# A change to a kernel

A Trainium2 kernel in Tile. Each change is traced through the code before it is run; then its result is given, and at the end why.

## The inputs

From the reference program:

~~~python
D_MODEL = 1024
BATCH = 1
SEQ = 1024
DEPTH = 2
N_A = max(1, DEPTH // 2)
N_B = DEPTH - N_A
D_RNN = 1280
RNN_BLOCKS = 10
RNN_BW = D_RNN // RNN_BLOCKS
CONV_WIDTH = 4
LRU_C = 8.0
N_HEADS = 8
QK_NOPE = 128
QK_ROPE = 64
V_DIM = 128
KV_RANK = 256
Q_RANK = 384
ROPE_THETA = 10000.0
Q_BLOCK = 128
ATTN_SCALE = (QK_NOPE + QK_ROPE) ** -0.5
EPS = 1e-6
kernel_name = "yoco_rglru_mla_hybrid"
_drawn_inputs = setup_inputs
def setup_inputs(seed: int = 0) -> dict:
    key = jax.random.key(seed)
    ks = jax.random.split(key, 24)
    f32 = jnp.float32
    nrm = lambda k, shape, fan_in: jax.random.normal(k, shape, f32) * (fan_in ** -0.5)
    gain = lambda k, shape: 1.0 + 0.02 * jax.random.normal(k, shape, f32)
    small = lambda k, shape: 0.01 * jax.random.normal(k, shape, f32)
    u = jax.random.uniform(ks[8], (N_A, D_RNN), f32, 0.9, 0.999)
    a0 = u ** (1.0 / LRU_C)
    lam = jnp.log(a0) - jnp.log1p(-a0)
    return {
        "x": jax.random.normal(ks[0], (BATCH, SEQ, D_MODEL), f32),
        "norm_a": gain(ks[1], (N_A, D_MODEL)),
        "w_in_a": nrm(ks[2], (N_A, D_MODEL, 2 * D_RNN), D_MODEL),
        "conv_w": nrm(ks[3], (N_A, CONV_WIDTH, D_RNN), CONV_WIDTH),
        "conv_b": small(ks[4], (N_A, D_RNN)),
        "w_rg": nrm(ks[5], (N_A, RNN_BLOCKS, RNN_BW, RNN_BW), RNN_BW),
        "b_rg": small(ks[6], (N_A, D_RNN)),
        "w_ig": nrm(ks[7], (N_A, RNN_BLOCKS, RNN_BW, RNN_BW), RNN_BW),
        "b_ig": small(ks[9], (N_A, D_RNN)),
        "lru_lambda": lam,
        "w_out_a": nrm(ks[10], (N_A, D_RNN, D_MODEL), D_RNN),
        "norm_kv": gain(ks[11], (D_MODEL,)),
        "w_dkv": nrm(ks[12], (D_MODEL, KV_RANK + QK_ROPE), D_MODEL),
        "kv_norm": gain(ks[13], (KV_RANK,)),
        "w_uk": nrm(ks[14], (KV_RANK, N_HEADS, QK_NOPE), KV_RANK),
        "w_uv": nrm(ks[15], (KV_RANK, N_HEADS, V_DIM), KV_RANK),
        "norm_b": gain(ks[16], (N_B, D_MODEL)),
        "w_in_b": nrm(ks[17], (N_B, D_MODEL, Q_RANK + N_HEADS * V_DIM), D_MODEL),
        "q_norm": gain(ks[18], (N_B, Q_RANK)),
        "w_uq": nrm(ks[19], (N_B, Q_RANK, N_HEADS, QK_NOPE + QK_ROPE), Q_RANK),
        "w_out_b": nrm(ks[20], (N_B, N_HEADS * V_DIM, D_MODEL), N_HEADS * V_DIM),
        "final_norm": gain(ks[21], (D_MODEL,)),
    }
def setup_inputs(seed=0):
    import zlib
    import numpy as np
    out = dict(_drawn_inputs(seed))
    spreads = {}
    factors = {'norm_a': 5.453,
     'b_rg': 8.0,
     'b_ig': 8.0,
     'norm_kv': 8.0,
     'kv_norm': 8.0,
     'norm_b': 8.0,
     'q_norm': 8.0,
     'final_norm': 2.748}
    for name, (base, spread) in spreads.items():
        noise = np.random.default_rng([zlib.crc32(name.encode()), seed]).standard_normal(out[name].shape)
        drawn = base * np.exp(spread * noise) if base else spread * noise
        out[name] = __import__('jax').numpy.asarray(drawn.astype(out[name].dtype))
    for name, factor in factors.items():
        out[name] = (out[name] * factor).astype(out[name].dtype)
    return out
~~~

## The kernel

This version passes the check below.

~~~python
from contextlib import ExitStack
import numpy as np
import concourse.bass as bass
import concourse.tile as tile
from concourse import mybir
from concourse.masks import make_identity
F32 = mybir.dt.float32
F32R = mybir.dt.float32r
AF = mybir.ActivationFunctionType
ALU = mybir.AluOpType
AX = mybir.AxisListType
PSUM = bass.MemoryType.PSUM
DRAM = bass.MemoryType.DRAM
S = 1024
D = 1024
NKT = 8
NCT = 10
NH = 8
EPS = 1e-6
SCALE = 192 ** -0.5
NEG = -1e30
P = 128
NPAGES = 37
HW = 512
NA, CW, CB, BR, BI, LAM, NKV, KVN, NB, QN, FN, NVEC = 0, 8, 48, 58, 68, 78, 88, 96, 98, 106, 109, 117
def trunk(tc, xT, wina, vecs, wgate, wouta, winc, wuk, wuv, wuq, wuqr, woutb, rope, outT, dbg=None):
    nc = tc.nc
    V, A, T, G = nc.vector, nc.scalar, nc.tensor, nc.gpsimd
    dbg = dbg or {}
    es = ExitStack()
    con = es.enter_context(tc.tile_pool(name="con", bufs=1))
    pgs = es.enter_context(tc.tile_pool(name="pgs", bufs=NPAGES))
    wp = es.enter_context(tc.tile_pool(name="wp", bufs=4))
    dp = es.enter_context(tc.tile_pool(name="dp", bufs=1, space=DRAM))
    uid = [0]
    def nm(s):
        uid[0] += 1
        return f"{s}_{uid[0]}"
    def page(dt=F32R):
        return pgs.tile([P, S], dt, tag="pg", name=nm("pg"))
    def f(ap):
        return ap.bitcast(F32)
    def hl(src, hi, lo):
        A.activation(out=hi, in_=src, func=AF.Copy)
        V.tensor_tensor(out=lo, in0=src, in1=f(hi), op=ALU.subtract)
    def wload(src, n, gain=None, tag="w", pool=wp, rb=2):
        raw = pool.tile([P, n], F32, tag=tag + "r", bufs=rb, name=nm("wr"))
        hi = pool.tile([P, n], F32R, tag=tag + "h", name=nm("wh"))
        lo = pool.tile([P, n], F32R, tag=tag + "l", name=nm("wl"))
        nc.sync.dma_start(out=raw, in_=src)
        if gain is not None:
            k = n // P
            r3 = raw.rearrange("p (k m) -> p k m", m=P)
            V.tensor_tensor(out=r3, in0=r3, in1=gain.unsqueeze(2).to_broadcast([P, k, P]), op=ALU.mult)
        hl(raw, hi, lo)
        return hi, lo
    def wtile(src, nk, gain=None, step=4):
        ks = []
        for k0 in range(0, nk, step):
            k1 = min(nk, k0 + step)
            hi, lo = wload(src[:, k0 * P:k1 * P], (k1 - k0) * P, None if gain is None else gain[:, k0:k1])
            for k in range(k1 - k0):
                ks.append((hi[:, k * P:(k + 1) * P], lo[:, k * P:(k + 1) * P]))
        return ks
    def mm3(ps, w, r, first, last):
        T.matmul(out=ps, lhsT=w[0], rhs=r[0], start=first, stop=False)
        T.matmul(out=ps, lhsT=w[0], rhs=r[1], start=False, stop=False)
        T.matmul(out=ps, lhsT=w[1], rhs=r[0], start=False, stop=last)
    def mmt(ps, ws, rs, sl):
        n = len(ws)
        for k in range(n):
            mm3(ps, ws[k], (rs[k][0][:, sl], rs[k][1][:, sl]), k == 0, k == n - 1)
    def hs(h):
        return slice(h * HW, (h + 1) * HW)
    vec = con.tile([P, NVEC], F32, name="vec")
    nc.sync.dma_start(out=vec, in_=vecs)
    eps = con.tile([P, 1], F32, name="eps")
    V.memset(eps, EPS)
    tiny = con.tile([P, 1], F32, name="tiny")
    V.memset(tiny, 1e-30)
    onesd = con.tile([P, P], F32, name="onesd")
    V.memset(onesd, 1.0)
    def rstd(acc_half, out, ps, inv, t1, t2):
        T.matmul(out=ps, lhsT=onesd, rhs=acc_half, start=True, stop=True)
        A.activation(out=t1, in_=ps, func=AF.Abs_reciprocal_sqrt, scale=inv, bias=eps)
        V.tensor_tensor(out=t2, in0=t1, in1=t1, op=ALU.mult)
        V.tensor_scalar(out=out, in0=ps, scalar1=inv, scalar2=EPS, op0=ALU.mult, op1=ALU.add)
        V.tensor_tensor(out=t2, in0=t2, in1=out, op=ALU.mult)
        V.tensor_scalar(out=t2, in0=t2, scalar1=-0.5, scalar2=1.5, op0=ALU.mult, op1=ALU.add)
        V.tensor_tensor(out=out, in0=t1, in1=t2, op=ALU.mult)
    ident = con.tile([P, P], F32, name="ident")
    make_identity(nc, ident)
    mask = con.tile([P, P], F32, name="mask")
    G.memset(mask, 0.0)
    G.affine_select(out=mask, in_=mask, compare_op=ALU.is_ge, fill=NEG, base=0, pattern=[[-1, P]], channel_multiplier=1)
    pr_ = ExitStack()
    rbp = pr_.enter_context(tc.tile_pool(name="rbp", bufs=1))
    pa = ExitStack()
    ta = pa.enter_context(tc.tile_pool(name="ta", bufs=2))
    pp = ExitStack()
    psp = pp.enter_context(tc.tile_pool(name="psp", bufs=8, space=PSUM))
    def tt(dt=F32):
        return ta.tile([P, HW], dt, tag="t", bufs=11, name=nm("t"))
    def pst():
        return psp.tile([P, HW], F32, tag="ps", name=nm("ps"))
    spc = con.tile([P, 2, NCT], F32, name="spc")
    lam = vec[:, LAM:LAM + NCT]
    def softplus():
        tl_ = [con.tile([P, NCT], F32, name=f"sp{i}") for i in range(5)]
        ti = con.tile([P, NCT], mybir.dt.int32, name="spi")
        y, n, fr, p_, q = tl_
        V.tensor_scalar(out=y, in0=lam, scalar1=-1.0, scalar2=None, op0=ALU.mult)
        V.tensor_tensor(out=y, in0=y, in1=lam, op=ALU.min)
        V.tensor_scalar(out=y, in0=y, scalar1=-87.0, scalar2=None, op0=ALU.max)
        V.tensor_scalar(out=n, in0=y, scalar1=1.4426950408889634, scalar2=None, op0=ALU.mult)
        V.tensor_copy(out=ti, in_=n)
        V.tensor_copy(out=n, in_=ti)
        V.scalar_tensor_tensor(out=fr, in0=n, scalar=-0.693359375, in1=y, op0=ALU.mult, op1=ALU.add)
        V.scalar_tensor_tensor(out=fr, in0=n, scalar=2.12194440e-4, in1=fr, op0=ALU.mult, op1=ALU.add)
        c = 1.0
        cs = []
        for k in range(1, 13):
            c /= k
            cs.append(c)
        V.tensor_scalar(out=p_, in0=fr, scalar1=cs[-1], scalar2=None, op0=ALU.mult)
        for k in range(len(cs) - 2, -1, -1):
            V.scalar_tensor_tensor(out=p_, in0=p_, scalar=cs[k], in1=fr, op0=ALU.add, op1=ALU.mult)
        V.tensor_scalar(out=n, in0=n, scalar1=127.0, scalar2=8388608.0, op0=ALU.add, op1=ALU.mult)
        V.tensor_copy(out=ti, in_=n)
        V.scalar_tensor_tensor(out=y, in0=p_, scalar=1.0, in1=ti.bitcast(F32), op0=ALU.add, op1=ALU.mult)
        V.tensor_scalar(out=n, in0=y, scalar1=2.0, scalar2=None, op0=ALU.add)
        V.reciprocal(out=fr, in_=n)
        V.tensor_tensor(out=fr, in0=fr, in1=y, op=ALU.mult)
        V.tensor_tensor(out=q, in0=fr, in1=fr, op=ALU.mult)
        V.tensor_scalar(out=p_, in0=q, scalar1=1.0 / 19, scalar2=None, op0=ALU.mult)
        for k in (17, 15, 13, 11, 9, 7, 5, 3):
            V.scalar_tensor_tensor(out=p_, in0=p_, scalar=1.0 / k, in1=q, op0=ALU.add, op1=ALU.mult)
        V.scalar_tensor_tensor(out=p_, in0=p_, scalar=1.0, in1=fr, op0=ALU.add, op1=ALU.mult)
        V.tensor_scalar(out=n, in0=lam, scalar1=-1.0, scalar2=0.0, op0=ALU.mult, op1=ALU.max)
        V.scalar_tensor_tensor(out=n, in0=p_, scalar=2.0, in1=n, op0=ALU.mult, op1=ALU.add)
        for i, s in enumerate((-8.0, 8.0)):
            V.tensor_scalar(out=spc[:, i, :], in0=n, scalar1=s, scalar2=None, op0=ALU.mult)
    accp = rbp.tile([P, S], F32, tag="rb", bufs=1, name="accp")
    wx = wtile(wina[0], NKT)
    xs, xrs = [], []
    for k in range(NKT):
        xr = page(F32)
        nc.sync.dma_start(out=xr, in_=xT[:, k, :])
        xrs.append(xr)
        if k == 1:
            wg = wtile(wina[NCT], NKT)
    for k in range(NKT):
        g = vec[:, NA + k:NA + k + 1]
        xh, xl = page(), page()
        A.activation(out=xh, in_=xrs[k], func=AF.Copy, scale=g)
        V.scalar_tensor_tensor(out=xl, in0=xrs[k], scalar=g, in1=f(xh), op0=ALU.mult, op1=ALU.subtract)
        xs.append((xh, xl))
    ps0 = [pst() for _ in range(4)]
    for k in range(NKT):
        for i in range(4):
            mm3(ps0[i], (wx, wg)[i // 2][k], (xs[k][0][:, hs(i % 2)], xs[k][1][:, hs(i % 2)]), k == 0, k == NKT - 1)
    for k in range(NKT):
        if k == 0:
            A.activation(out=accp, in_=xrs[k], func=AF.Square)
        else:
            A.activation(out=xrs[k], in_=xrs[k], func=AF.Square)
            V.tensor_tensor(out=accp, in0=accp, in1=xrs[k], op=ALU.add)
    rb = accp
    for h in range(2):
        t1, t2 = tt(), tt()
        rstd(accp[:, hs(h)], rb[:, hs(h)], pst(), 1.0 / D, t1, t2)
    softplus()
    ys = []
    w_next = None
    for ct in range(NCT):
        rgh, rgl = wload(wgate[ct], 2 * P, tag="s", pool=ta, rb=1)
        if ct:
            wg = wtile(wina[NCT + ct], NKT)
            ps = [pst(), pst()]
            for h in range(2):
                mmt(ps[h], wx, xs, hs(h))
        else:
            ps = ps0[:2]
        cwv = [vec[:, CW + NCT * j + ct:CW + NCT * j + ct + 1] for j in range(4)]
        cbv = vec[:, CB + ct:CB + ct + 1]
        xcs = []
        xb_prev = None
        for h in range(2):
            xb = ta.tile([P, 3 + HW], F32, tag="xb", name=nm("xb"))
            if h == 0:
                V.memset(xb[:, 0:3], 0.0)
            else:
                V.tensor_copy(out=xb[:, 0:3], in_=xb_prev[:, HW:HW + 3])
            V.tensor_tensor(out=xb[:, 3:], in0=ps[h], in1=rb[:, hs(h)], op=ALU.mult)
            xb_prev = xb
            xc = tt()
            A.activation(out=xc, in_=xb[:, 3:], func=AF.Identity, scale=cwv[3], bias=cbv)
            for j in (2, 1, 0):
                V.scalar_tensor_tensor(out=xc, in0=xb[:, j:j + HW], scalar=cwv[j], in1=xc, op0=ALU.mult, op1=ALU.add)
            xch = tt(F32R)
            xcl = tt(F32R)
            hl(xc, xch, xcl)
            xcs.append((xc, xch, xcl))
        if ct + 1 < NCT:
            wx = wtile(wina[ct + 1], NKT)
        gt = page(F32)
        for h in range(2):
            if ct:
                pg = pst()
                mmt(pg, wg, xs, hs(h))
            else:
                pg = ps0[2 + h]
            gf = gt[:, hs(h)]
            V.tensor_tensor(out=gf, in0=pg, in1=rb[:, hs(h)], op=ALU.mult)
            A.activation(out=gf, in_=gf, func=AF.Silu)
        st = []
        for h in range(2):
            xc, xch, xcl = xcs[h]
            pr, pi = pst(), pst()
            mm3(pr, (rgh[:, 0:P], rgl[:, 0:P]), (xch, xcl), True, True)
            mm3(pi, (rgh[:, P:], rgl[:, P:]), (xch, xcl), True, True)
            thr, thi = tt(), tt()
            A.activation(out=thr, in_=pr, func=AF.Sigmoid, bias=vec[:, BR + ct:BR + ct + 1])
            A.activation(out=thi, in_=pi, func=AF.Sigmoid, bias=vec[:, BI + ct:BI + ct + 1])
            V.tensor_tensor(out=xc, in0=xc, in1=thi, op=ALU.mult)
            st.append((xc, thr))
        av = []
        for h in range(2):
            xc, thr = st[h]
            th, a_ = tt(), tt()
            A.activation(out=th, in_=thr, func=AF.Tanh, scale=spc[:, 1, ct:ct + 1])
            A.activation(out=a_, in_=thr, func=AF.Exp, scale=spc[:, 0, ct:ct + 1])
            A.activation(out=thr, in_=a_, func=AF.Square)
            V.scalar_tensor_tensor(out=thr, in0=thr, scalar=1.0, in1=th, op0=ALU.add, op1=ALU.mult)
            av.append(a_)
        yh, yl = page(), page()
        for h in range(2):
            b_, thr = st[h]
            A.activation(out=thr, in_=thr, func=AF.Sqrt, bias=tiny)
            V.tensor_tensor(out=b_, in0=b_, in1=thr, op=ALU.mult)
            V.tensor_tensor_scan(out=b_, data0=av[h], data1=b_, initial=0.0 if h == 0 else st[0][0][:, HW - 1:HW],
                                 op0=ALU.mult, op1=ALU.add)
            gf = gt[:, hs(h)]
            V.tensor_tensor(out=gf, in0=gf, in1=b_, op=ALU.mult)
            hl(gf, yh[:, hs(h)], yl[:, hs(h)])
        ys.append((yh, yl))
    if 'y' in dbg:
        for ct in range(NCT):
            nc.sync.dma_start(out=dbg['y'][ct, 0], in_=f(ys[ct][0]))
            nc.sync.dma_start(out=dbg['y'][ct, 1], in_=f(ys[ct][1]))
    x1d = dp.tile([NKT, P, S], F32, name="x1d")
    xs1 = [(page(), page()) for _ in range(NKT)]
    acc1 = rbp.tile([P, S], F32, tag="rb", bufs=1, name="acc1")
    wo = wtile(wouta[0], NCT)
    for dt in range(NKT):
        wc, wo = wo, wtile(wouta[dt + 1], NCT) if dt + 1 < NKT else None
        for h in range(2):
            po = pst()
            mmt(po, wc, ys, hs(h))
            xr = ta.tile([P, HW], F32, tag="xb", name=nm("xr"))
            nc.sync.dma_start(out=xr, in_=xT[:, dt, hs(h)])
            x1 = tt()
            V.tensor_tensor(out=x1, in0=po, in1=xr, op=ALU.add)
            hl(x1, xs1[dt][0][:, hs(h)], xs1[dt][1][:, hs(h)])
            nc.sync.dma_start(out=x1d[dt, :, hs(h)], in_=x1)
            if dt == 0:
                A.activation(out=acc1[:, hs(h)], in_=x1, func=AF.Square)
            else:
                sq = tt()
                A.activation(out=sq, in_=x1, func=AF.Square)
                V.tensor_tensor(out=acc1[:, hs(h)], in0=acc1[:, hs(h)], in1=sq, op=ALU.add)
    if 'x1' in dbg:
        for k in range(NKT):
            nc.sync.dma_start(out=dbg['x1'][k, 0], in_=f(xs1[k][0]))
            nc.sync.dma_start(out=dbg['x1'][k, 1], in_=f(xs1[k][1]))
    pa.close()
    pc = ExitStack()
    tcp = pc.enter_context(tc.tile_pool(name="tcp", bufs=2, reuse_waits="tile"))
    r1 = acc1
    for h in range(2):
        t1 = tcp.tile([P, HW], F32, tag="t1", name=nm("t1"))
        t2 = tcp.tile([P, HW], F32, tag="t2", name=nm("t2"))
        rstd(acc1[:, hs(h)], r1[:, hs(h)], pst(), 1.0 / D, t1, t2)
    cs = tcp.tile([P, S], F32, name="cs", bufs=1)
    sn = tcp.tile([P, S], F32, name="sn", bufs=1)
    nc.sync.dma_start(out=cs, in_=rope[0])
    nc.sync.dma_start(out=sn, in_=rope[1])
    gkv, gb = vec[:, NKV:NKV + NKT], vec[:, NB:NB + NKT]
    order = [(winc[m], NKT, gkv if m < 3 else gb) for m in range(6 + NH)]
    wq_ = [wtile(*order.pop(0))]
    def wnext():
        if order:
            wq_.append(wtile(*order.pop(0)))
        return wq_.pop(0)
    def lowrank(m0, n, gcol, gain, fac):
        out = [(page(), page()) for _ in range(n)]
        ts = [page(F32) for _ in range(n)]
        acc = [tcp.tile([P, HW], F32, tag=f"acc{h}", name=nm("acc"), bufs=1) for h in range(2)]
        for j in range(n):
            w = wnext()
            for h in range(2):
                ps = pst()
                mmt(ps, w, xs1, hs(h))
                t = ts[j][:, hs(h)]
                V.tensor_tensor(out=t, in0=ps, in1=r1[:, hs(h)], op=ALU.mult)
                if j == 0:
                    A.activation(out=acc[h], in_=t, func=AF.Square)
                else:
                    sq = tcp.tile([P, HW], F32, tag="t1", name=nm("sq"))
                    A.activation(out=sq, in_=t, func=AF.Square)
                    V.tensor_tensor(out=acc[h], in0=acc[h], in1=sq, op=ALU.add)
        g = vec[:, gcol:gcol + n]
        if fac != 1.0:
            gs = tcp.tile([P, n], F32, tag="gs", name=nm("gs"), bufs=1)
            V.tensor_scalar(out=gs, in0=g, scalar1=fac, scalar2=None, op0=ALU.mult)
            g = gs
        for h in range(2):
            t1 = tcp.tile([P, HW], F32, tag="t1", name=nm("t1"))
            t2 = tcp.tile([P, HW], F32, tag="t2", name=nm("t2"))
            rstd(acc[h], acc[h], pst(), 1.0 / (P * n), t1, t2)
            for j in range(n):
                t = ts[j][:, hs(h)]
                V.scalar_tensor_tensor(out=t, in0=t, scalar=g[:, j:j + 1], in1=acc[h], op0=ALU.mult, op1=ALU.mult)
                hl(t, out[j][0][:, hs(h)], out[j][1][:, hs(h)])
        return out
    ckv = lowrank(0, 2, KVN, gkv, 1.0)
    sgn = con.tile([P, 1], F32, name="sgn")
    for j in range(4):
        V.memset(sgn[32 * j:32 * j + 32, :], -1.0 if j % 2 == 0 else 1.0)
    w = wnext()
    R1, R2 = page(), page()
    for h in range(2):
        ps = pst()
        mmt(ps, w, xs1, hs(h))
        ta_ = tcp.tile([P, HW], F32, tag="t1", name=nm("ka"))
        tb_ = tcp.tile([P, HW], F32, tag="t2", name=nm("kb"))
        V.tensor_tensor(out=ta_, in0=ps, in1=r1[:, hs(h)], op=ALU.mult)
        for j in range(4):
            i = j ^ 1
            nc.sync.dma_start(out=tb_[32 * j:32 * j + 32, :], in_=ta_[32 * i:32 * i + 32, :])
        V.tensor_tensor(out=ta_, in0=ta_, in1=cs[:, hs(h)], op=ALU.mult)
        V.scalar_tensor_tensor(out=tb_, in0=tb_, scalar=sgn, in1=sn[:, hs(h)], op0=ALU.mult, op1=ALU.mult)
        V.tensor_tensor(out=ta_, in0=ta_, in1=tb_, op=ALU.add)
        hl(ta_, R1[:, hs(h)], R2[:, hs(h)])
    cq = lowrank(3, 3, QN, gb, SCALE)
    gd = dp.tile([NH, P, S], F32, name="gd")
    for j in range(NH):
        w = wnext()
        gt = page(F32)
        for h in range(2):
            ps = pst()
            mmt(ps, w, xs1, hs(h))
            g = gt[:, hs(h)]
            V.tensor_tensor(out=g, in0=ps, in1=r1[:, hs(h)], op=ALU.mult)
            t = tcp.tile([P, HW], F32, tag="t1", name=nm("tg"))
            A.activation(out=t, in_=g, func=AF.Sigmoid)
            V.tensor_tensor(out=g, in0=g, in1=t, op=ALU.mult)
        nc.sync.dma_start(out=gd[j], in_=gt)
    qsd = dp.tile([4, 2 * P, S], F32, name="qsd")
    for g in range(2):
        wa, wb = wtile(wuqr[2 * g], 3), wtile(wuqr[2 * g + 1], 3)
        for h in range(2):
            pA, pB = pst(), pst()
            mmt(pA, wa, cq, hs(h))
            mmt(pB, wb, cq, hs(h))
            for c, (o1, o2, op) in enumerate(((cs, sn, ALU.subtract), (sn, cs, ALU.add))):
                t1 = tcp.tile([P, HW], F32, tag="t1", name=nm("t1"))
                t2 = tcp.tile([P, HW], F32, tag="t2", name=nm("t2"))
                V.tensor_tensor(out=t1, in0=pA, in1=o1[:, hs(h)], op=ALU.mult)
                V.tensor_tensor(out=t2, in0=pB, in1=o2[:, hs(h)], op=ALU.mult)
                V.tensor_tensor(out=t1, in0=t1, in1=t2, op=op)
                th = tcp.tile([P, HW], F32R, tag="th", name=nm("th"))
                tl = tcp.tile([P, HW], F32R, tag="tl", name=nm("tl"))
                hl(t1, th, tl)
                nc.sync.dma_start(out=qsd[c, g * P:(g + 1) * P, hs(h)], in_=f(th))
                nc.sync.dma_start(out=qsd[2 + c, g * P:(g + 1) * P, hs(h)], in_=f(tl))
    pc.close()
    pr_.close()
    pp.close()
    pt = ExitStack()
    tp = pt.enter_context(tc.tile_pool(name="tp", bufs=2, reuse_waits="tile"))
    pss = pt.enter_context(tc.tile_pool(name="pss", bufs=2, space=PSUM, reuse_waits="tile"))
    def pm():
        return pss.tile([P, HW], F32, tag="pm", bufs=4, name=nm("pm"))
    vt = {}
    def kqv(hd):
        wk, wq = wtile(wuk[hd], 2), wtile(wuq[hd], 3)
        k, q = (page(), page()), (page(), page())
        qs = page()
        for c in range(4):
            nc.sync.dma_start(out=f(qs[32 * c:32 * c + 32, :]), in_=qsd[c, 32 * hd:32 * hd + 32, :])
        def proj(w, src, dst, h):
            ps = pm()
            mmt(ps, w, src, hs(h))
            hl(ps, dst[0][:, hs(h)], dst[1][:, hs(h)])
        work = [lambda a=a, h=h: proj(*a, h) for a in ((wq, cq, q), (wk, ckv, k)) for h in range(2)]
        if hd % 2 == 0:
            uh, ul = wload(wuv[hd // 2], 512)
            v = [(page(), page()) for _ in range(2)]
            vt[hd // 2] = v
            def vals(sp):
                ps = pm()
                for sb in range(2):
                    o = ps[:, sb * 256:(sb + 1) * 256]
                    c0 = (sp * 2 + sb) * P
                    for kt in range(2):
                        ch, cl = ckv[kt][0][:, c0:c0 + P], ckv[kt][1][:, c0:c0 + P]
                        u = slice(kt * 256, (kt + 1) * 256)
                        T.matmul(out=o, lhsT=ch, rhs=uh[:, u], start=kt == 0, stop=False)
                        T.matmul(out=o, lhsT=ch, rhs=ul[:, u], start=False, stop=False)
                        T.matmul(out=o, lhsT=cl, rhs=uh[:, u], start=False, stop=kt == 1)
                t = v[sp // 2]
                sl = slice((sp % 2) * HW, (sp % 2 + 1) * HW)
                hl(ps, t[0][:, sl], t[1][:, sl])
            work += [lambda sp=sp: vals(sp) for sp in range(4)]
        return (k, q, qs), work
    def scores(hd, qb, k, q, qs):
        nk = (qb + 1) * P
        ps = pss.tile([P, S], F32, tag="s", name=nm("s"))
        ql = slice(qb * P, nk)
        for c0 in range(0, nk, HW):
            c = slice(c0, min(nk, c0 + HW))
            T.matmul(out=ps[:, c], lhsT=q[0][:, ql], rhs=k[0][:, c], start=True, stop=False)
            T.matmul(out=ps[:, c], lhsT=q[0][:, ql], rhs=k[1][:, c], start=False, stop=False)
            T.matmul(out=ps[:, c], lhsT=q[1][:, ql], rhs=k[0][:, c], start=False, stop=False)
            T.matmul(out=ps[:, c], lhsT=qs[:, ql], rhs=R1[:, c], start=False, stop=False)
            T.matmul(out=ps[:, c], lhsT=qs[:, ql], rhs=R2[:, c], start=False, stop=True)
        V.tensor_tensor(out=ps[:, ql], in0=ps[:, ql], in1=mask, op=ALU.add)
        m = tp.tile([P, 1], F32, tag="m", bufs=4, name=nm("m"))
        V.tensor_reduce(out=m, in_=ps[:, 0:nk], axis=AX.X, op=ALU.max, negate=True)
        p_ = page(F32)
        l = tp.tile([P, 1], F32, tag="l", bufs=4, name=nm("l"))
        A.activation(out=p_[:, 0:nk], in_=ps[:, 0:nk], func=AF.Exp, bias=m, accum_out=l)
        V.reciprocal(out=l, in_=l)
        V.tensor_scalar(out=p_[:, 0:nk], in0=p_[:, 0:nk], scalar1=l, scalar2=None, op0=ALU.mult)
        return p_
    def transposes(qb, p_, pts):
        for b0 in range(0, qb + 1, 4):
            b1 = min(qb + 1, b0 + 4)
            ps = pm()
            for b in range(b0, b1):
                T.transpose(out=ps[:, (b - b0) * P:(b - b0 + 1) * P], in_=p_[:, b * P:(b + 1) * P], identity=ident)
            th, tl = pts[b0 // 4]
            c = (qb % 4) * P
            src = ps[:, 0:(b1 - b0) * P].rearrange("p (k q) -> p k q", q=P)
            hl(src, th[:, 0:b1 - b0, c:c + P], tl[:, 0:b1 - b0, c:c + P])
    def pv(hd, g, pts):
        ps = pm()
        v = vt[hd // 2]
        nb = 4 * (g + 1)
        for b in range(nb):
            c = slice(max(0, b - 4 * g) * P, HW)
            vs = slice((b % 4) * 256 + (hd % 2) * P, (b % 4) * 256 + (hd % 2) * P + P)
            vh, vl = v[b // 4][0][:, vs], v[b // 4][1][:, vs]
            th, tl = pts[b // 4][0][:, b % 4, c], pts[b // 4][1][:, b % 4, c]
            T.matmul(out=ps[:, c], lhsT=vh, rhs=th, start=b == 0, stop=False)
            T.matmul(out=ps[:, c], lhsT=vh, rhs=tl, start=False, stop=False)
            T.matmul(out=ps[:, c], lhsT=vl, rhs=th, start=False, stop=b == nb - 1)
        y = gates[hd][:, hs(g)]
        V.tensor_tensor(out=y, in0=ps, in1=y, op=ALU.mult)
    gates = []
    heads, work = {}, []
    heads[0], work = kqv(0)
    for wk in work:
        wk()
    work = []
    items = [(hd, qb) for hd in range(NH) for qb in range(8)]
    pend = {}
    pts = {}
    late = []
    LOOK = 1
    for i in range(LOOK):
        pend[items[i]] = scores(*items[i], *heads[0])
    for i, (hd, qb) in enumerate(items):
        if qb == 0:
            gt = page(F32)
            nc.sync.dma_start(out=gt, in_=gd[hd])
            gates.append(gt)
            if hd + 1 < NH:
                heads[hd + 1], work = kqv(hd + 1)
        if i + LOOK < len(items):
            nh = items[i + LOOK]
            if nh[1] == 0:
                while work:
                    work.pop(0)()
            pend[nh] = scores(*nh, *heads[nh[0]])
        for _ in range(2 if qb < 4 else 1):
            if work:
                work.pop(0)()
        g = qb // 4
        if qb % 4 == 0:
            pts[hd, g] = [tuple(tp.tile([P, 4, HW], F32R, tag=f"pt{i}", name=nm("pt")) for i in range(2)) for _ in range(g + 1)]
        transposes(qb, pend.pop((hd, qb)), pts[hd, g])
        if late:
            pv(*late.pop())
        if qb % 4 == 3:
            late.append((hd, g, pts.pop((hd, g))))
    while late:
        pv(*late.pop())
    if 'y2' in dbg:
        for j in range(NH):
            nc.sync.dma_start(out=dbg['y2'][j], in_=gates[j])
    ysb = []
    for hd in range(NH):
        yh, yl = page(), page()
        for h in range(2):
            hl(gates[hd][:, hs(h)], yh[:, hs(h)], yl[:, hs(h)])
        ysb.append((yh, yl))
    wob = []
    for dt in range(NKT):
        wh, wl = page(), page()
        for c in range(2):
            raw = wp.tile([P, HW], F32, tag="wr", bufs=2, name=nm("wr"))
            nc.sync.dma_start(out=raw, in_=woutb[dt, :, hs(c)])
            hl(raw, wh[:, hs(c)], wl[:, hs(c)])
        wob.append([(wh[:, k * P:(k + 1) * P], wl[:, k * P:(k + 1) * P]) for k in range(NKT)])
    pt.close()
    pd = ExitStack()
    td = pd.enter_context(tc.tile_pool(name="td", bufs=2, reuse_waits="tile"))
    psd = pd.enter_context(tc.tile_pool(name="psd", bufs=8, space=PSUM, reuse_waits="tile"))
    for c0, n in ((0, 512), (512, 256), (768, 256)):
        c = slice(c0, c0 + n)
        x2s = []
        acc = td.tile([P, n], F32, tag="acc", name=nm("acc"))
        for dt in range(NKT):
            po = psd.tile([P, HW], F32, tag="ps", name=nm("po"))[:, 0:n]
            mmt(po, wob[dt], ysb, c)
            x2 = td.tile([P, n], F32, tag="x2", name=nm("x2"), bufs=10)
            nc.sync.dma_start(out=x2, in_=x1d[dt, :, c])
            V.tensor_tensor(out=x2, in0=po, in1=x2, op=ALU.add)
            if dt == 0:
                A.activation(out=acc, in_=x2, func=AF.Square)
            else:
                sq = td.tile([P, n], F32, tag="sq", name=nm("sq"))
                A.activation(out=sq, in_=x2, func=AF.Square)
                V.tensor_tensor(out=acc, in0=acc, in1=sq, op=ALU.add)
            x2s.append(x2)
        t1 = td.tile([P, n], F32, tag="t1", name=nm("t1"))
        t2 = td.tile([P, n], F32, tag="t2", name=nm("t2"))
        rstd(acc, acc, psd.tile([P, HW], F32, tag="ps", name=nm("po"))[:, 0:n], 1.0 / D, t1, t2)
        for dt in range(NKT):
            V.scalar_tensor_tensor(out=x2s[dt], in0=x2s[dt], scalar=vec[:, FN + dt:FN + dt + 1], in1=acc, op0=ALU.mult, op1=ALU.mult)
            nc.sync.dma_start(out=outT[dt, :, c], in_=x2s[dt])
    pd.close()
    es.close()
def layouts(i):
    a = {k: np.asarray(v) for k, v in i.items()}
    c = np.ascontiguousarray
    def tiles(w, mt):
        k, m = w.shape
        return c(w.reshape(k // P, P, m // mt, mt).transpose(2, 1, 0, 3).reshape(m // mt, P, -1))
    def cols(v):
        return v.reshape(-1, P).T
    o = {}
    o["xT"] = c(a["x"][0].T.reshape(NKT, P, S).transpose(1, 0, 2))
    o["wina"] = tiles(a["w_in_a"][0], P)
    vec = [cols(a["norm_a"][0])] + [cols(a["conv_w"][0][j]) for j in range(4)]
    vec += [cols(a[n][0]) for n in ("conv_b", "b_rg", "b_ig", "lru_lambda")]
    vec += [cols(a["norm_kv"]), cols(a["kv_norm"]), cols(a["norm_b"][0]), cols(a["q_norm"][0]), cols(a["final_norm"])]
    o["vecs"] = c(np.concatenate(vec, axis=1))
    o["wgate"] = c(np.concatenate([a["w_rg"][0], a["w_ig"][0]], axis=2))
    o["wouta"] = tiles(a["w_out_a"][0], P)
    dkv, inb = a["w_dkv"], a["w_in_b"][0]
    o["winc"] = tiles(np.concatenate([dkv, dkv[:, 256:], inb], axis=1), P)
    o["wuk"] = tiles(a["w_uk"].reshape(256, -1), P)
    o["wuv"] = tiles(a["w_uv"].reshape(256, -1), 256)
    uq = a["w_uq"][0]
    o["wuq"] = tiles(c(uq[:, :, :128]).reshape(384, -1), P)
    r = uq[:, :, 128:].reshape(384, 2, 4, 2, 32).transpose(0, 1, 3, 2, 4)
    o["wuqr"] = tiles(c(r).reshape(384, 512), P)
    o["woutb"] = tiles(a["w_out_b"][0], P)
    inv = (10000.0 ** (-np.arange(0, 64, 2) / 64.0)).astype(np.float32)
    ang = np.arange(S, dtype=np.float32)[None, :] * np.tile(inv, 4)[:, None]
    o["rope"] = c(np.stack([np.cos(ang), np.sin(ang)]).astype(np.float32))
    return o
def kernel(**inputs):
    import concourse.bacc as _bacc
    from concourse.bass_utils import run_bass_kernel_spmd as _run
    arrays = layouts(inputs)
    nc = _bacc.Bacc("TRN2", target_bir_lowering=False, num_devices=1)
    args = [nc.dram_tensor(n, v.shape, mybir.dt.from_np(v.dtype), kind="ExternalInput").ap() for n, v in arrays.items()]
    out = nc.dram_tensor("outT", (NKT, P, S), F32, kind="ExternalOutput").ap()
    with tile.TileContext(nc, schedule_with_timeline_sim=True) as tc:
        trunk(tc, *args, out)
    r = _run(nc, [arrays], core_ids=[0])
    y = r.results[0]["outT"].reshape(D, S)
    return np.ascontiguousarray(y.T)[None]
~~~

## The check

Each version is built for the chip and then run in the instruction-level simulator with its race detector on. The run must end, and the outputs must be finite and agree with the reference within bounds. A version can fail by a data race, a semaphore race, a deadlock, NaN or inf, wrong values, a read of memory that it has not written, or a refusal by the build. The simulator fills memory that was never written with NaN and refuses most reads of bytes that still belong to an earlier tile. Tile gives a tile its slot at its first write; tiles of one tag take their slots in the order in which the code first writes them, while other ready work may be reordered; a deadlock over slots is found when the kernel is built. The race detector takes semaphore waits and drains, with what follows from them, as order. Queue order serves between TensorE's matmuls and transposes, except in the row-tile case below; on another engine it does not order a compute instruction's write after an earlier compute instruction's read, whatever the distance. It also counts as data races, when nothing orders them, two engines on one PSUM bank and 32-partition quadrant, reads included; two matmuls from different row tiles of one tiling mode into one bank and quadrant; and two Pool instructions in which different Q7 cores both read or both write the same 16 partitions, the cores being counted from each operand's start partition. A wait on an engine's compute instruction covers its earlier compute instructions. Most reads of SBUF or PSUM bytes last written under another tensor's name are refused, padding included.

## Change 1, to the kernel above

~~~diff
--- before.py
+++ after.py
@@ -20,7 +20,7 @@
 SCALE = 192 ** -0.5
 NEG = -1e30
 P = 128
-NPAGES = 37
+NPAGES = 36
 HW = 512
 NA, CW, CB, BR, BI, LAM, NKV, KVN, NB, QN, FN, NVEC = 0, 8, 48, 58, 68, 78, 88, 96, 98, 106, 109, 117
 def trunk(tc, xT, wina, vecs, wgate, wouta, winc, wuk, wuv, wuq, wuqr, woutb, rope, outT, dbg=None):
@@ -43,10 +43,10 @@
     def hl(src, hi, lo):
         A.activation(out=hi, in_=src, func=AF.Copy)
         V.tensor_tensor(out=lo, in0=src, in1=f(hi), op=ALU.subtract)
-    def wload(src, n, gain=None, tag="w", pool=wp, rb=2):
+    def wload(src, n, gain=None, tag="w", pool=wp, rb=2, hb=4):
         raw = pool.tile([P, n], F32, tag=tag + "r", bufs=rb, name=nm("wr"))
-        hi = pool.tile([P, n], F32R, tag=tag + "h", name=nm("wh"))
-        lo = pool.tile([P, n], F32R, tag=tag + "l", name=nm("wl"))
+        hi = pool.tile([P, n], F32R, tag=tag + "h", bufs=hb, name=nm("wh"))
+        lo = pool.tile([P, n], F32R, tag=tag + "l", bufs=hb, name=nm("wl"))
         nc.sync.dma_start(out=raw, in_=src)
         if gain is not None:
             k = n // P
@@ -100,7 +100,7 @@
     pp = ExitStack()
     psp = pp.enter_context(tc.tile_pool(name="psp", bufs=8, space=PSUM))
     def tt(dt=F32):
-        return ta.tile([P, HW], dt, tag="t", bufs=11, name=nm("t"))
+        return ta.tile([P, HW], dt, tag="t", bufs=14, name=nm("t"))
     def pst():
         return psp.tile([P, HW], F32, tag="ps", name=nm("ps"))
     spc = con.tile([P, 2, NCT], F32, name="spc")
@@ -171,16 +171,7 @@
         rstd(accp[:, hs(h)], rb[:, hs(h)], pst(), 1.0 / D, t1, t2)
     softplus()
     ys = []
-    w_next = None
-    for ct in range(NCT):
-        rgh, rgl = wload(wgate[ct], 2 * P, tag="s", pool=ta, rb=1)
-        if ct:
-            wg = wtile(wina[NCT + ct], NKT)
-            ps = [pst(), pst()]
-            for h in range(2):
-                mmt(ps[h], wx, xs, hs(h))
-        else:
-            ps = ps0[:2]
+    def conv(ct, ps):
         cwv = [vec[:, CW + NCT * j + ct:CW + NCT * j + ct + 1] for j in range(4)]
         cbv = vec[:, CB + ct:CB + ct + 1]
         xcs = []
@@ -201,18 +192,21 @@
             xcl = tt(F32R)
             hl(xc, xch, xcl)
             xcs.append((xc, xch, xcl))
-        if ct + 1 < NCT:
-            wx = wtile(wina[ct + 1], NKT)
+        return xcs
+    def gates_a(ct, wg, pgs_):
         gt = page(F32)
         for h in range(2):
-            if ct:
+            if pgs_ is None:
                 pg = pst()
                 mmt(pg, wg, xs, hs(h))
             else:
-                pg = ps0[2 + h]
+                pg = pgs_[h]
             gf = gt[:, hs(h)]
             V.tensor_tensor(out=gf, in0=pg, in1=rb[:, hs(h)], op=ALU.mult)
             A.activation(out=gf, in_=gf, func=AF.Silu)
+        return gt
+    def rgig(ct, ws, xcs):
+        rgh, rgl = ws
         st = []
         for h in range(2):
             xc, xch, xcl = xcs[h]
@@ -224,6 +218,8 @@
             A.activation(out=thi, in_=pi, func=AF.Sigmoid, bias=vec[:, BI + ct:BI + ct + 1])
             V.tensor_tensor(out=xc, in0=xc, in1=thi, op=ALU.mult)
             st.append((xc, thr))
+        return st
+    def tail(ct, st, gt):
         av = []
         for h in range(2):
             xc, thr = st[h]
@@ -244,6 +240,24 @@
             V.tensor_tensor(out=gf, in0=gf, in1=b_, op=ALU.mult)
             hl(gf, yh[:, hs(h)], yl[:, hs(h)])
         ys.append((yh, yl))
+    prev = None
+    for ct in range(NCT):
+        ps = ps0[:2]
+        if ct:
+            ps = [pst(), pst()]
+            for h in range(2):
+                mmt(ps[h], wx, xs, hs(h))
+        ws = wload(wgate[ct], 2 * P, tag="s", pool=ta, rb=1, hb=1)
+        if ct + 1 < NCT:
+            wx = wtile(wina[ct + 1], NKT)
+        xcs = conv(ct, ps)
+        if prev is not None:
+            tail(*prev)
+        gt = gates_a(ct, wg, None if ct else ps0[2:])
+        if ct + 1 < NCT:
+            wg = wtile(wina[NCT + ct + 1], NKT)
+        prev = (ct, rgig(ct, ws, xcs), gt)
+    tail(*prev)
     if 'y' in dbg:
         for ct in range(NCT):
             nc.sync.dma_start(out=dbg['y'][ct, 0], in_=f(ys[ct][0]))
~~~

### Trace

**Step 1. Hunks in order.**
- `NPAGES = 36`: pool `pgs`, tag "pg", one slot fewer (slot = [128, 1024] fp32, 4 KiB per partition). Every `page()` in every phase draws on it.
- `wload(..., hb=4)`: tags "wh"/"wl" get explicit `bufs=hb`; the gate weights use tags "sh"/"sl".
- `tt`: tag "t" in `ta`, 11 to 14 slots.
- The RG-LRU loop body becomes `conv`, `gates_a`, `rgig`, `tail`. Touched: "t", "xb", "pg", "ps", "sr"/"sh"/"sl", "wr"/"wh"/"wl".
- The new driver runs `tail(*prev)` one channel tile late, and loads `wx`, `wg` and `ws` at new points, with `ws` at `hb=1`.

**Step 2. Space.** "pg" loses 4096 bytes. "t" gains 3 × 2048 = 6144. "sh" and "sl" had the pool's 2 slots of 256 × 4 = 1024 bytes and now have 1 each: minus 2048. Net: 0 in the first phase. "wh"/"wl" stay at 4, since `wp` has `bufs=4`. Later phases lose 4 KiB each. No space refusal comes from this.

**Step 3. Tag "t" under the skew. Do 14 slots suffice?** In trip ct=1, `st` of ct=0 holds (xc, thr) × 2 = 4. `conv(1)` adds xc, xch, xcl × 2 = 6, giving 10. `tail(0)` adds th and a_ × 2 = 4, giving 14. Every tile that `tail(0)` waits for is already written. Then th, a_ and the old st are released, and `rgig(1)` adds thr, thi × 2 to 6, giving 10. Trip 9 is the same, and the last `tail(9)` has 4 + 4. In trip 0 the peak is 6 + 4. It fits exactly at its peak.

**Step 4. "sh"/"sl" with one slot.** `ws` of ct=1 is written in trip 1. Its slot needs the matmuls of `rgig(0)`, which stand in trip 0. Those matmuls wait for `conv(0)`, for `ws` of ct=0, and for "ps" banks. No cycle.

**Step 5. "wh"/"wl" with four slots.** `wx` and `wg` take two each at the start. In trip 0, `wx` for ct=1 takes slots whose readers, the ps0 matmuls, stand above. `gates_a(0)` takes ps0[2:], so `wg(0)` is also finished when `wg(1)` loads. In trip 1, `mmt(ps[h], wx, ...)` precedes the load of `wx(2)`, and `gates_a(1)` precedes `wg(2)`. In trip 9 neither load occurs. Each name is bound to the right column: `wina[ct + 1]` for wx, `wina[NCT + ct + 1]` for wg.

**Step 6. Values and operands.** `tail(ct, st, gt)` gets its own tuple, so `spc[:, 1, ct:ct + 1]` is that of the previous tile. `ys` is appended in order 0..9, the last by the final `tail(*prev)`. The initial value for h=1 reads `st[0][0][:, HW - 1:HW]` after the scan of h=0, with the tracked dependency. ps0 banks 0 and 1 are read in `conv(0)`, banks 2 and 3 in `gates_a(0)`. No new kind of operand appears. "ps" has 8 banks: the readers of ps0 also need `rb`, whose `rstd` takes two banks after the four of ps0, and in the loop the readers need no later bank.

**Step 7. "pg" in the first two phases.** Start: xrs 8 + xs 16 = 24. Trip 9: xs 16, ys(0..8) 18, gt(9) 1 = 35; even if gt(8) is still held the count is 36. `tail(9)` writes yh and yl after every reader of xs, so xs slots can be free. Output projection: ys 20 plus `xs1` 16 = 36 at dt=7, when the h=0 write claims the last pair while h=1 still reads ys. That is exactly 36, so it fits.

**Step 8. "pg" in the low-rank phase.** xs1 16, ckv 4, R1/R2 2, cq 6 plus ts 3 = 31. The gates add a rotating page to 28. This is comfortable.

**Step 9. "pg" in attention. Which trip is the peak?** Persistent: ckv 4, cq 6, R1 and R2 2 = 12 while a later `kqv` still reads ckv and cq. Each head has k 2, q 2, qs 1 = 5. Each v pair of heads has 4. `gates` gains one page per head, all read at the end by `hl(gates[hd]...)`.
- hd=0, later trips: 12 + 1 + 10 + 4 = 27, plus probabilities.
- hd=3: 12 + 4 gates + heads 3 and 4 (10) + v[1] and v[2] (8) = 34.
- hd=5: 12 + 6 gates + heads 5 and 6 (10) + v[2] and v[3] (8) = 36.
- hd=6: 12 + 7 + 10 + v[3] 4 = 33.

**Step 10. Are all 36 really live at once in hd=5?** At qb=0 `kqv(6)` puts 8 items in `work`: q0, q1, k0, k1, vals 0..3. `for _ in range(2 if qb < 4 else 1)` pops two per trip, so vals(2) and vals(3), which first write `v[3][1]`, run at qb=3. In trip qb=4, `scores(5, 5)` calls `p_ = page(F32)`, and its first write is the Exp activation. First writes of a tag go in code order, so the two pages of `v[3][1]` come before this one.

Releases that could precede it:
- head 5's k, q and qs are read by `scores(5, 6)` and `scores(5, 7)`, later.
- head 6's five are read from `scores(6, 0)` on.
- v[2] is read by `pv(5, 1)`, which needs the transposes of qb=5..7 and thus this very p_.
- v[3] is read by `pv(6, ...)`.
- ckv and cq are read by `kqv(7)`, whose "pm" tiles come in code order behind the one that the transposes of this p_ write.
- R1 and R2 are read by every later score.
- gates 0..5 are read after the loop.

p_(5,4) can go, as `transposes(4)` needs no page. The 36 others cannot.

**Step 11. Does the count agree with the earlier constant?** With 37 slots exactly one remains for p_, and transposing (5,4) frees it for (5,5), because that ready work can move ahead of the Exp. That resolves 38 nominal pages against 37 slots. With 36 none remains. The Exp of (5,5) waits for a slot, and every slot's release waits on work behind that Exp. No reordering breaks this.

**Step 12. Weighing.** The restructured recurrence holds in slots, order and values. The page reduction covers the first phases exactly, but attention at head 5 needs 36 held pages plus one probability page. The shortage exists on every schedule and should be found when slots are allotted at the build, before any simulation. The forecast is a slot deadlock.

Verdict before the run: it deadlocks (chance of passing: 4 in 100).

### Result

The version deadlocked.

~~~text
DeadlockException: Deadlock detected!
Tile wr_1449_7370 (needed by I-7371, InstDMACopy from kernel.py::528) is waiting for a slot of tag 'wr' of pool 'wp' (bufs=2); all of that tag's slots are held by wr_1445_7360, wr_1446_7364.
Tile pg_1282_6606 (needed by I-6608, InstActivation from kernel.py::447) is waiting for a slot of tag 'pg' of pool 'pgs' (bufs=36); all of that tag's slots are held by pg_1015_5331, pg_1083_5646, pg_1098_5675, pg_1099_5676, pg_1100_5677, pg_1101_5678, pg_1162_6031, pg_1169_6045, pg_1170_6046, pg_1171_6047, pg_1172_6048, pg_1173_6049, pg_1230_6346, pg_1237_6360, pg_1238_6361, pg_1239_6362, pg_1240_6363, pg_1241_6364, pg_1245_6375, pg_1246_6376, pg_1247_6377, pg_1248_6378, pg_613_3191, pg_614_3192, pg_615_3193, pg_616_3194, pg_651_3390, pg_652_3391, pg_659_3466, pg_660_3467, pg_661_3468, pg_662_ [cut]
Tile s_1297_6671 (needed by I-6672, InstMatmult from kernel.py::437) is waiting for a slot of tag 's' of pool 'pss' (bufs=2); all of that tag's slots are held by s_1280_6592, s_1291_6640.
If the tiles on a line above must be live at the same time, raise bufs= for their tag or give some of them another tag.
  line 597, in kernel: with tile.TileContext(nc, schedule_with_timeline_sim=True) as tc:
~~~

## Trying a fix

Steps 10 and 11 found it: pg_1282_6606, wanted by the Exp at 447, is the page of `scores(5, 5)`; `bufs=36` is `NPAGES = 36`. A repair must free two pages there; one `work` item per trip delays `v[3][1]` past head 5's last score, keeping the saved page.

~~~diff
--- before.py
+++ after.py
@@ -499,5 +499,5 @@
                     work.pop(0)()
             pend[nh] = scores(*nh, *heads[nh[0]])
-        for _ in range(2 if qb < 4 else 1):
+        for _ in range(1):
             if work:
                 work.pop(0)()
~~~

At head 5, q, k and `v[3][0]` come at qb=0, 2 and 4, leaving 34 held pages and two for probabilities. `vals(2)` runs at qb=6, behind `scores(5, 7)`, which releases head 5's five pages. Seven items run by then; the `while work` drain takes the eighth before `scores(6, 0)`. Space is unchanged. The risk is a shortage of "pm" or "pt" slots under the new interleaving, or a later fault. Chance of passing: 88 in 100.

The patched version passed the check.

The pass confirms that attention goes through with 36 pages; it does not test "pm" or "pt" margins, and the patched version was not run on a chip. The patch cures the fault and keeps all of the change, but places every `work` item of the next head after the first one later in the code. The try's "must free two pages" is false: one suffices, since 36 held plus one rotating fitted 37. Another place is `NPAGES = 37`, with space found elsewhere.

## Why change 1 failed

The rule is the check's own: slots go by first write, in code order within a tag. A temporary page whose use lets other pages go therefore needs a slot of its own beyond all those held. The earlier kernel had the same 36 holders at head 5 but 37 slots, so one slot rotated for the probabilities. The "s" and "wr" lines look like consequences.

On a chip. The build stops while the instructions are being ordered, so no program exists and nothing reaches a chip.

The trace in hindsight. The forecast was right, and the cause is the one reached. Steps 9 to 11 decided it and hold. The result bears out step 11: p_(5,4), which the numbering makes pg_1275, is not among the holders, so its slot did go before the stop. The printed list is cut, but its names are sorted as text and it goes from pg_1248 straight to pg_613, past the place of pg_1275. The failing build stopped in attention, so it said little about run-time values or races in the reordered recurrence of steps 3 to 6. The patched version keeps that recurrence and passed.

To carry over. When a shared page pool loses a slot, count the live pages in every phase that draws on it, including the trip where next-head prefetch, kept gates and both value groups overlap, and leave one for the temporary page whose use must release the others.
